# A change to a kernel

A Trainium2 kernel in Tile for eight cores. Each change is traced through the code before it is run; then its result is given, and at the end why.

## The inputs

From the reference program:

~~~python
D_MODEL = 2048
BATCH = 1
SEQ = 256
DEPTH = 1
CHUNK = 64
PLE_DIM = 256
ATT_HEAD_DIM = 64
ATT_HEADS = D_MODEL // ATT_HEAD_DIM
ATT_KV_HEADS = ATT_HEADS // 8
WINDOW = 128
WIN_CHUNKS = WINDOW // CHUNK
ROPE_THETA = 10000.0
ATT_WIDTH = ATT_HEADS * ATT_HEAD_DIM
ATT_KV_WIDTH = ATT_KV_HEADS * ATT_HEAD_DIM
DN_KEY_DIM = 128
DN_VAL_DIM = 128
DN_HEADS = D_MODEL // DN_VAL_DIM
DN_QK_WIDTH = DN_HEADS * DN_KEY_DIM
DN_V_WIDTH = DN_HEADS * DN_VAL_DIM
DN_CONV_CH = 2 * DN_QK_WIDTH + DN_V_WIDTH
CONV_WIDTH = 4
D_FF = ((8 * D_MODEL + 3 * 256 - 1) // (3 * 256)) * 256
IN_SPLITS = (ATT_WIDTH, ATT_KV_WIDTH, ATT_KV_WIDTH, DN_QK_WIDTH, DN_QK_WIDTH, DN_V_WIDTH,
             DN_V_WIDTH, DN_HEADS, DN_HEADS, D_MODEL, D_MODEL)
IN_IS_VALUE = (False, False, True, False, False, True, False, False, False, False, False)
IN_WIDTH = sum(IN_SPLITS)
LN_EPS = 1e-5
RMS_EPS = 1e-6
L2_EPS = 1e-6
DEEPNORM_ALPHA = (2.0 * DEPTH) ** 0.25
~~~

The reference program's inputs, by name, type and shape, before any split over the cores:

~~~text
x: bfloat16 [1, 256, 2048]
p: bfloat16 [1, 1, 256, 256]
w_in: bfloat16 [1, 2048, 14880]
b_in: bfloat16 [1, 14880]
att_sinks: bfloat16 [1, 32]
dn_conv_w: bfloat16 [1, 4, 6144]
dn_a_log: bfloat16 [1, 16]
dn_dt_bias: bfloat16 [1, 16]
dn_norm_g: bfloat16 [1, 128]
w_br_att: bfloat16 [1, 2048, 2048]
w_br_dn: bfloat16 [1, 2048, 2048]
w_out: bfloat16 [1, 2048, 2048]
ln_mix_g: bfloat16 [1, 2048]
ln_mix_b: bfloat16 [1, 2048]
w_ffn_gate: bfloat16 [1, 2048, 5632]
w_ffn_up: bfloat16 [1, 2048, 5632]
w_ffn_down: bfloat16 [1, 5632, 2048]
w_ple_gate: bfloat16 [1, 2048, 2048]
b_ple_gate: bfloat16 [1, 2048]
w_ple_proj: bfloat16 [1, 256, 2048]
ln_ffn_g: bfloat16 [1, 2048]
ln_ffn_b: bfloat16 [1, 2048]
~~~

## The kernel

This version passes the check below. Parts that the changes do not touch are left out, as marked.

~~~python
from contextlib import ExitStack
import ml_dtypes
import numpy as np
import concourse.bass as bass
from concourse import mybir
from concourse.kernels.custom_comms.operand import get_peer_info
from concourse.libnrt import PhysicalAddress, logical_to_physical_core_id
F32 = mybir.dt.float32
BF = mybir.dt.bfloat16
ALU = mybir.AluOpType
AF = mybir.ActivationFunctionType
AX = mybir.AxisListType
ALPHA = 2.0**0.25
ROWS = ((0, 32), (32, 64), (64, 128))
C8 = ("core_a", "core_b", "hbm")
AQ, AK, AV, DQ, DK, DV, DZ, DB, DA, GA, GB = (
    0, 2048, 2304, 2560, 4608, 6656, 8704, 10752, 10768, 10784, 12832)
def input_shard_spec():
    return {
        "att_sinks": (None, C8),
        "dn_a_log": (None, C8),
        "dn_dt_bias": (None, C8),
# ... lines 23 to 34 left out
CB = {}
# ... lines 36 to 38 left out
    def put(name, a):
        a = np.asarray(a, np.float32)
        full = np.zeros((128, a.shape[1]), np.float32)
        if a.shape[0] == 64:
            a = np.concatenate([a, a], axis=0)
        full[: a.shape[0]] = a
        CB[name] = (sum(p.shape[1] for p in parts), a.shape[0], a.shape[1])
        parts.append(full)
# ... lines 47 to 75 left out
def kernel(tc, ins, outs):
    with ExitStack() as es:
        _kernel(tc, ins, outs, es)
def _kernel(tc, ins, outs, es_):
# ... lines 80 to 89 left out
    V, A, P, PE = nc.vector, nc.scalar, nc.gpsimd, nc.tensor
    def bc(ap, shape):
        return ap.to_broadcast(shape)
# ... lines 93 to 97 left out
    def PS(shape, dt=F32, tag="a"):
        return pp.tile(shape, dt, name="ps" + tag, tag=tag, bufs={"c": 4, "f": 2, "a": 2}[tag])
    def S(shape, dt, name):
        return sp.tile(shape, dt, name=name)
    bA = gp.tile([128, 4096], BF, name="bA")
    G = gp.tile([128, 12288], BF, name="G")
    st_g = gp.tile([128, 2, 256], BF, name="st_g")
    fs_g = [gp.tile([128, 8 * (t + 1), 2], F32, name="fs_g%d" % t) for t in range(2)]
    kv_g = gp.tile([128, 8, 128], BF, name="kv_g")
    ba_g = gp.tile([32, 256], F32, name="ba_g")
# ... lines 108 to 119 left out
    def scratch(i, dt, parts, a):
        v = G[0:parts, 8192 + i * 512:8192 + (i + 1) * 512]
        if dt == F32:
            v = v.bitcast(F32)
        return v.rearrange("p (a b) -> p a b", a=a)
    def scratch2(i):
        return G[:, 4096 + i * 256:4096 + (i + 1) * 256].rearrange("p (a b) -> p a b", a=4)
    si = iter(cc.sems)
    def gather(dst, src, pat="R p f -> S p R f"):
        sem = next(si)
        inc = cc.remote_dma_broadcast_einops(dst, src, remote_sem=sem, repeat=pat)
        cc.wait_inc(sem, inc, acquire=[dst])
    def send(sem, dst, src, pat="R p f -> S p R f"):
        return cc.remote_dma_broadcast_einops(dst, src, remote_sem=sem, repeat=pat)
# ... lines 134 to 149 left out
    def E(shape, dt, name, tag=None, bufs=None):
        kw = {} if tag is None else dict(tag=tag, bufs=bufs or 1)
        return ea_.tile(shape, dt, name=name, **kw)
    ci = S([128, 320], BF, "ci")
    A.dma_start(out=ci[:], in_=ci_d[:, :])
# ... lines 155 to 158 left out
    wft = wp.tile([128, 16, 2, 256], BF, name="wft")
# ... lines 160 to 170 left out
    def C(name):
        o, p, n = CB[name]
        return cb[:p, o:o + n]
# ... lines 174 to 179 left out
    A.dma_start(out=rows1[0:8, :], in_=b_in[0, DQ:DB].rearrange("(s c) -> s c", s=4)[:, bass.ds(o256, 256)].rearrange("s (j c) -> s j c", j=2))
    A.dma_start(out=rows1[8:32, :],
                in_=ins["dn_conv_w"][0].rearrange("t (s c) -> (t s) c", s=3)[:, bass.ds(o256, 256)].rearrange("a (j c) -> a j c", j=2))
    bbias = S([32, 1], BF, "bbias")
    A.dma_start(out=bbias[:], in_=b_in[0, DB:DB + 32].rearrange("(p o) -> p o", o=1), allow_slow_non_contiguous=True)
    alog = S([128, 2], BF, "alog")
    A.dma_start(out=alog[:], in_=ins["dn_a_log"][:, :].to_broadcast([128, 2]))
    dtb = S([128, 2], BF, "dtb")
    A.dma_start(out=dtb[:], in_=ins["dn_dt_bias"][:, :].to_broadcast([128, 2]))
# ... lines 189 to 216 left out
    def wtile(cols, name):
        return wp.tile([128, 16, cols], BF, name=name, tag="w8", bufs=9)
    def wload(t, src, c0, n, pieces=1):
        r = src.rearrange("(k p) c -> p k c", p=128)
        st = 16 // pieces
        for i in range(pieces):
            nc.sync.dma_start(out=t[:, i * st:(i + 1) * st, c0:c0 + n], in_=r[:, i * st:(i + 1) * st, :])
    def wcols(base, n, mul=None):
        off = base + (o256 if mul is None else mul)
        return w_in[:, bass.ds(off, n)]
    wba = wp.tile([128, 16, 32], BF, name="wba")
    wdk = wtile(256, "wdk")
    def wpiece(t, src, n, st):
        r = src.rearrange("(k p) c -> p k c", p=128)
        return nc.sync.dma_start(out=t[:, n * st:(n + 1) * st, :], in_=r[:, n * st:(n + 1) * st, :])
    def chain(prev, fn):
        with tc.issue_after(prev.ins):
            return fn()
# ... lines 235 to 245 left out
    def projF(w, pair, after):
        ps = PS([128, 2, 256], tag="f")
        for j in range(pair):
            for k in range(16):
                with tc.issue_after((after[0] if j * 16 + k < 24 else after[1]).ins):
                    i_ = PE.matmul(ps[:, j, :], lhsT=w[:, k, j * 128:(j + 1) * 128], rhs=xT[:, k, :],
                              start=(k == 0), stop=(k == 15))
        p_last.append(i_)
        return ps
    bao = E([32, 32], F32, "bao")
    xTo = wft[:, 12].rearrange("p z b -> p (z b)").rearrange("p (k t) -> p k t", k=16)
    def ba_mm(after):
        V.tensor_copy(xTo, xT[:, :, bass.ds(pid * 32, 32)])
        bat = PS([32, 32])
        with tc.issue_after(after.ins):
            for k in range(16):
                i_ = PE.matmul(bat[:], lhsT=wba[:, k, :], rhs=xTo[:, k, :], start=(k == 0), stop=(k == 15))
        A.activation(bao[:], bat[:], AF.Identity, bias=bbf[:])
        gather(ba_g[:].rearrange("p (r f) -> p r f", r=8), bao[:])
        return i_
    def ba_stage():
        bap = PS([128, 4, 32])
        for h in range(2):
            for c in range(4):
                with tc.issue_after(k_i.ins):
                    bap_i = PE.matmul(bap[hp[h], c, :], lhsT=ba_g[:, c * 64:(c + 1) * 64], rhs=cf[0:32, 128:160], start=True, stop=True)
        for z in (1, 0):
            for h in range(2):
                V.tensor_copy(bal[hp[h], z], bap[hp[h], :, bass.ds(pid * 2 + (h + 16 * z), 1)].rearrange("p c o -> p (c o)"))
        return bap_i
# ... lines 276 to 280 left out
    def M(i):
        return sm[:, i, :]
    def MB(i, n):
        return bc(sm[:, i, :].unsqueeze(2), [128, 4, n])
# ... lines 285 to 322 left out
    def conv_fin(acc, dst):
        th = E([128, 2, 256], F32, "th", "th", 1)
        A.activation(th[:], acc[:], AF.Tanh, scale=0.5)
        V.scalar_tensor_tensor(out=dst[:], in0=th[:], scalar=1.0, in1=acc[:], op0=ALU.add, op1=ALU.mult)
# ... lines 327 to 333 left out
    def k_mm(ks):
        for k in ks:
            for j in range(2):
                i_ = PE.matmul(kps[:, j, :], lhsT=wdk[:, k, j * 128:(j + 1) * 128], rhs=xT[:, k, :],
                               start=(k == 0 and j == 0), stop=(k == 15), skip_group_check=True)
        return i_
# ... lines 340 to 353 left out
    with tc.issue_after(ld.ins):
        wkv = wp.tile([128, 16, 128], BF, name="wkv")
# ... lines 356 to 379 left out
    A.activation(M(2), M(1), AF.Exp, scale=-1.0)
# ... lines 381 to 405 left out
    D = E([128, 4, 64], F32, "D")
# ... lines 407 to 416 left out
                PE.matmul(ssk[hp[h], c:c + 1], lhsT=sq[:, h, c * 64:(c + 1) * 64], rhs=ones[:, 0:1], start=True, stop=True)
    V.tensor_scalar(out=M(7), in0=ssk[:], scalar1=4e-6, scalar2=None, op0=ALU.add)
    V.reciprocal(M(8), M(7))
    V.tensor_scalar(out=M(9), in0=M(6), scalar1=1.0, scalar2=0.5, op0=ALU.add, op1=ALU.mult)
    V.tensor_tensor(out=M(10), in0=M(9), in1=M(8), op=ALU.mult)
    V.tensor_tensor(out=D[:], in0=D[:], in1=MB(10, 64), op=ALU.mult)
    gk = PS([128, 4, 64], tag="c")
    for h in range(2):
        for c in range(4):
            cs = slice(c * 64, (c + 1) * 64)
            PE.matmul(gk[hp[h], c, :], lhsT=ck[:, h, cs], rhs=ck[:, h, cs], start=True, stop=True)
    def tokT(src, dst):
        tpp = PS([128, 4, 128])
        for h in range(2):
            for c in range(4):
                i_ = PE.matmul(tpp[hp[h], c, :], lhsT=src[:, h, c * 64:(c + 1) * 64], rhs=ident, start=True, stop=True)
        A.copy(dst, tpp[:])
        return i_
    kT = scratch(2, BF, 128, 4)
    kT_i = tokT(ck, kT)
    N = E([128, 4, 64], BF, "N", "NP", 1)
    V.tensor_tensor(out=N[:], in0=gk[:], in1=D[:], op=ALU.mult)
    Nb = {}
    for n_, b in enumerate((1, 2, 4, 8, 16, 32)):
        Nb[b] = scratch2(n_)
        (V if b <= 2 else P).tensor_tensor(out=Nb[b], in0=N[:], in1=bc(C("mask%d" % b).unsqueeze(1), [128, 4, 64]), op=ALU.mult)
    def XTt(nm):
        return E([128, 4, 64], BF, nm, nm, 2)
    def mm8(ps, l, r):
        for h in range(2):
            for c in range(4):
                i_ = PE.matmul(ps[hp[h], c, :], lhsT=l[hp[h], c, :], rhs=r(h, c), start=True, stop=True)
        return i_
    X_ = XTt("X")
    X_is = []
    X0_i = V.tensor_tensor(out=X_[:], in0=bc(idd.unsqueeze(1), [128, 4, 64]), in1=Nb[1], op=ALU.subtract)
    X_is.append(X0_i)
    tps = PS([128, 4, 64], tag="c")
    mm8(tps, X_, lambda h, c: idd[hp[h], :])
    T_ = XTt("T")
    A.copy(T_[:], tps[:])
    for b in (2, 4, 8, 16, 32):
        zp = PS([128, 4, 64], tag="c")
        mm8(zp, Nb[b], lambda h, c: T_[hp[h], c, :])
        Z = E([128, 4, 64], BF, "Z", "Z", 2)
        A.copy(Z[:], zp[:])
        if b < 32:
            tp_ = PS([128, 4, 64], tag="c")
            mm8(tp_, X_, lambda h, c: Z[hp[h], c, :])
            T2 = XTt("T")
            V.tensor_tensor(out=T2[:], in0=T_[:], in1=tp_[:], op=ALU.subtract)
        xp = PS([128, 4, 64], tag="c")
        xp_i = mm8(xp, Z, lambda h, c: X_[hp[h], c, :])
        X2 = XTt("X")
        X_is.append(V.tensor_tensor(out=X2[:], in0=X_[:], in1=xp[:], op=ALU.subtract))
        X_, T_ = X2, T2
    V.tensor_scalar(out=M(11), in0=M(7), scalar1=0.25, scalar2=None, op0=ALU.mult)
    V.tensor_tensor(out=M(13), in0=M(10), in1=eg[:, 4:8], op=ALU.mult)
    kd = E([128, 4, 128], BF, "kd")
    kTe = scratch(4, BF, 128, 4)
    P.tensor_tensor(out=kTe, in0=kT, in1=bc(eg[:, 0:4].unsqueeze(2), [128, 4, 128]), op=ALU.mult)
    P.tensor_tensor(out=M(12), in0=M(11), in1=half[:], op=ALU.pow)
    P.tensor_tensor(out=kd[:], in0=kT, in1=MB(13, 128), op=ALU.mult)
    P.tensor_tensor(out=D[:], in0=D[:], in1=bc(U.unsqueeze(1), [128, 4, 64]), op=ALU.mult)
    vacc = conv_pool(wdv, 2, (bap_i, kT_i), lambda o, i, c: A.mul(o, i, c), (0, 0, 1, 1, 2, 2))
    conv_fin(vacc, cv)
    vT = scratch(3, BF, 128, 4)
    tokT(cv, vT)
    vTs = scratch(5, BF, 128, 4)
    P.tensor_tensor(out=vTs, in0=vT, in1=MB(12, 128), op=ALU.mult)
    qacc = conv_pool(wdq, 0, (p_last[0], p_last[0]),
                     lambda o, i, c: P.tensor_scalar(out=o, in0=i, scalar1=c, scalar2=None, op0=ALU.mult), (4, 4, 4, 5, 5, 5))
    egr = E([128, 8, 64], BF, "egr")
    for h in range(2):
        erp = PS([128, 4, 64])
        with tc.issue_after(xp_i.ins):
            PE.matmul(erp[:].rearrange("p a b -> p (a b)"), lhsT=ones_f[hp[h], :], rhs=gU[hp[h]].rearrange("p a b -> p (a b)"), start=True, stop=True)
        A.activation(egr[:, 4 * h:4 * h + 4, :], erp[:], AF.Exp)
    u = E([128, 4, 128], BF, "u")
    nw = E([128, 4, 128], BF, "nw")
    wpz = PS([128, 4, 128], tag="c")
    up = PS([128, 4, 128], tag="c")
    mm8(wpz, X_, lambda h, c: kTe[hp[h], c, :])
    mm8(up, X_, lambda h, c: vTs[hp[h], c, :])
    A.mul(nw[:], wpz[:], -1.0)
    A.copy(u[:], up[:])
    Mt = E([128, 4, 128], BF, "Mt")
    Qe = E([128, 6, 64], BF, "Qe")
    Sf = E([128, 2, 128], F32, "Sf")
    Sb = E([128, 3, 2, 128], BF, "Sb")
    s1 = [PS([128, 3, 128], tag="c") for _ in range(2)]
    sps = [PS([128, 2, 128], tag="c") for _ in range(2)]
    for h in range(2):
        PE.matmul(s1[h][:, 0, :], lhsT=kd[hp[h], 0, :], rhs=u[hp[h], 0, :], start=True, stop=True)
        for c in (1, 2):
            PE.matmul(s1[h][:, c, :], lhsT=nw[hp[h], c, :], rhs=kd[hp[h], c, :], start=True, stop=True)
    for h in range(2):
        for c in (1, 2):
            PE.matmul(sps[h][:, c - 1, :], lhsT=kd[hp[h], c, :], rhs=u[hp[h], c, :], start=(c == 1), stop=False, skip_group_check=True)
    for h in range(2):
        A.copy(Sb[:, 0, h, :], s1[h][:, 0, :])
        A.copy(Mt[:, h:4:2, :], s1[h][:, 1:3, :])
    conv_fin(qacc, cq)
    pr2 = S([128, 44], F32, "pr2")
    tp = PS([128, 128], BF)
    pr2_i = PE.transpose(tp[:], rows2[:], ident)
    V.tensor_copy(pr2[:, 0:40], tp[:, 0:40])
    for z in range(2):
        V.tensor_copy(pr2[:, 40 + 2 * z:42 + 2 * z], pr2[:, bass.ds(pid * 2 + (8 + 16 * z), 2)])
    def flat(t):
        return t[:].rearrange("p a b -> p (a b)")
    pskv = PS([128, 128], tag="f")
    for k in range(16):
        kv_i = PE.matmul(pskv[:], lhsT=wkv[:, k, :], rhs=xTh[:, k, :], start=(k == 0), stop=(k == 15))
    kvh = E([128, 128], BF, "kvh")
    A.copy(kvh[:], pskv[:])
    wbra = wtile(256, "wbra")
    A.copy(wbra[0:1, 0, 0:1], kvh[0:1, 127:128])
    ld = wpiece(wbra, ins["w_br_att"][0], 0, 16)
    wbrd = wtile(256, "wbrd")
    ld = chain(ld, lambda: wpiece(wbrd, ins["w_br_dn"][0], 0, 16))
    wpp = wp.tile([128, 2, 256], BF, name="wpp")
    pls = S([128, 2, 256], BF, "pls")
    wout = wtile(256, "wout")
    ld = chain(ld, lambda: wpiece(wout, ins["w_out"][0], 0, 16))
    bpg = S([128, 256], BF, "bpg")
    lng = S([128, 256], BF, "lng")
    lnb = S([128, 256], BF, "lnb")
    wfg, wfu = ins["w_ffn_gate"][0], ins["w_ffn_up"][0]
    ld = chain(ld, lambda: nc.sync.dma_start(out=wpp[:], in_=ins["w_ple_proj"][0].rearrange("(k p) c -> p k c", p=128)))
    ld = chain(ld, lambda: nc.sync.dma_start(out=pls[:], in_=ins["p"][0, 0].rearrange("(t p) c -> p t c", p=128)))
    wg01 = wtile(256, "wg01")
    ld = chain(ld, lambda: wpiece(wg01, wfg[:, 0:256], 0, 16))
    wu01 = wtile(256, "wu01")
    ld = chain(ld, lambda: wpiece(wu01, wfu[:, 0:256], 0, 16))
    gather(kv_g[:], kvh[:])
    kvb = E([128, 256], BF, "kvb")
    kvb_i = V.tensor_scalar(out=kvb[:].rearrange("p (a b) -> p a b", a=2), in0=kv_g[:, bass.ds((pid // 2) * 2, 2), :], scalar1=pr2[:, 2:3], scalar2=None, op0=ALU.add)
    zbb = S([128, 4], F32, "zbb")
    V.tensor_scalar(out=zbb[:, 0:2], in0=pr1[:, 6:8], scalar1=0.5, scalar2=None, op0=ALU.mult)
    V.tensor_scalar(out=zbb[:, 2:4], in0=pr1[:, 6:8], scalar1=pr2[:, 7:8], scalar2=None, op0=ALU.mult)
    zps = PS([128, 2, 256], tag="f")
    def z_proj(j, ks, after):
        with tc.issue_after(after.ins):
            for k in ks:
                i_ = PE.matmul(zps[:, j, :], lhsT=wdz[:, k, j * 128:(j + 1) * 128], rhs=xT[:, k, :], start=(k == 0), stop=(k == 15))
        return i_
    zp_i = z_proj(0, range(16), kv_i)
    zp_i = z_proj(1, range(4), zp_i)
    for h in range(2):
        with tc.issue_after(zp_i.ins):
            sp1_i = PE.matmul(sps[h][:, 0, :], lhsT=Mt[:, h, :], rhs=Sb[:, 0, h, :], start=False, stop=True, skip_group_check=True)
    A.copy(Sf[:, 0, :], s1[0][:, 0, :])
    A.copy(Sf[:, 1, :], s1[1][:, 0, :])
    for h in range(2):
        V.scalar_tensor_tensor(out=Sb[:, 1, h, :], in0=Sf[:, h, :], scalar=dch[:, h * 4 + 1:h * 4 + 2], in1=sps[h][:, 0, :], op0=ALU.mult, op1=ALU.add)
    for h in range(2):
        V.scalar_tensor_tensor(out=Sf[:, h, :], in0=Sf[:, h, :], scalar=dch[:, h * 4 + 1:h * 4 + 2], in1=sps[h][:, 0, :], op0=ALU.mult, op1=ALU.add)
    sqq = E([128, 2, 256], BF, "sqq")
    A.activation(sqq[:], cq[:], AF.Square, scale=float(np.sqrt(4e-6 * 128)))
    kq = PS([128, 4, 64])
    for h in range(2):
        for c in range(4):
            cs = slice(c * 64, (c + 1) * 64)
            with tc.issue_after(sp1_i.ins):
                kq_i = PE.matmul(kq[hp[h], c, :], lhsT=ck[:, h, cs], rhs=cq[:, h, cs], start=True, stop=True)
    PT = E([128, 4, 64], BF, "PT", "NP", 1)
    V.tensor_tensor(out=PT[:], in0=kq[:], in1=D[:], op=ALU.mult)
    qd = E([128, 2, 4, 64], BF, "qd")
    P.tensor_tensor(out=qd[:].rearrange("p h c t -> p (h c) t"), in0=cq[:].rearrange("p h (c t) -> p (h c) t", c=4), in1=egr[:], op=ALU.mult)
    z_proj(1, range(4, 8), kq_i)
    qp = [PS([128, 3, 64]) for _ in range(2)]
    ops = [PS([128, 256], tag="c") for _ in range(2)]
    for h in range(2):
        for c in (1, 2, 3):
            PE.matmul(qp[h][:, c - 1, :], lhsT=nw[hp[h], c, :], rhs=PT[hp[h], c, :], start=True, stop=True)
    for h in range(2):
        for c in range(4):
            PE.matmul(ops[h][:, c * 64:c * 64 + 64], lhsT=u[hp[h], c, :], rhs=PT[hp[h], c, :], start=(c == 0), stop=False, skip_group_check=True)
    for h in range(2):
        with tc.issue_after(kvb_i.ins):
            V.tensor_tensor(out=Qe[:, h:6:2, :], in0=qp[h][:], in1=qd[:, h, 1:4, :], op=ALU.add)
    for h in range(2):
        with tc.issue_after(kq_i.ins):
            sp_i = PE.matmul(sps[h][:, 1, :], lhsT=Mt[:, 2 + h, :], rhs=Sb[:, 1, h, :], start=False, stop=True, skip_group_check=True)
    for h in range(2):
        V.scalar_tensor_tensor(out=Sb[:, 2, h, :], in0=Sf[:, h, :], scalar=dch[:, h * 4 + 2:h * 4 + 3], in1=sps[h][:, 1, :], op0=ALU.mult, op1=ALU.add)
    z_proj(1, range(8, 16), sp_i)
    zb = E([128, 2, 256], F32, "zb")
    zt = E([128, 2, 256], F32, "zt", "th", 1)
    for j in range(2):
        A.activation(zt[:, j, :], zps[:, j, :], AF.Tanh, scale=0.5, bias=zbb[:, j:j + 1])
        zb_i = A.activation(zb[:, j, :], zps[:, j, :], AF.Identity, scale=pr2[:, 7:8], bias=zbb[:, 2 + j:3 + j])
    zg = E([128, 2, 256], F32, "zg")
    with tc.issue_after(kvb_i.ins):
        V.scalar_tensor_tensor(out=zg[:], in0=zt[:], scalar=1.0, in1=zb[:], op0=ALU.add, op1=ALU.mult)
    with tc.issue_after(zb_i.ins):
        lnexp_i = A.preload_act_table_set("natural_log_exp_and_others")
    krp = PS([128, 2, 256])
    PE.matmul(krp[:, 0, :], lhsT=C("dupi"), rhs=kvb[:], start=True, stop=True)
    kr_i = PE.matmul(krp[:, 1, :], lhsT=C("dupp"), rhs=kvb[:], start=True, stop=True)
    vps = PS([128, 3, 128], BF)
    for wi in range(3):
        PE.transpose(vps[:, wi, :], kvb[:, wi * 64:wi * 64 + 128], ident)
    vw = E([128, 3, 64], BF, "vw")
    A.copy(vw[:], vps[:, :, 64:128])
    kr = E([128, 256], BF, "kr")
    t1 = G[:, 8192:8704].rearrange("p (a b) -> p a b", a=2)
    t2 = G[:, 11264:11776].rearrange("p (a b) -> p a b", a=2)
    t3 = G[:, 11776:12288].rearrange("p (a b) -> p a b", a=2)
    co = CB["cos"][0]
    V.tensor_tensor(out=t3, in0=krp[:], in1=cb[:, co:co + 512].rearrange("p (a b) -> p a b", a=2), op=ALU.mult)
    V.tensor_tensor(out=kr[:], in0=t3[:, 0], in1=t3[:, 1], op=ALU.add)
    psq = PS([128, 2, 256], tag="f")
    def q_proj(j, after):
        with tc.issue_after(after.ins):
            for k in range(16):
                i_ = PE.matmul(psq[:, j, :], lhsT=waq[:, k, j * 128:(j + 1) * 128], rhs=xT[:, k, :], start=(k == 0), stop=(k == 15))
        return i_
    q0_i = q_proj(0, kr_i)
    mine_dn = S([128, 2, 256], BF, "mine_dn")
    osq = E([128, 2, 256], BF, "osq")
    for h in range(2):
        for c in (1, 2, 3):
            qe_i = PE.matmul(ops[h][:, c * 64:c * 64 + 64], lhsT=Sb[:, c - 1, h, :], rhs=Qe[:, (c - 1) * 2 + h, :], start=False, stop=True, skip_group_check=True)
        osq_i = A.activation(osq[:, h], ops[h][:], AF.Square, scale=float(np.sqrt(4.0 / 128)))
    q_proj(1, qe_i)
    qs = E([128, 2, 256], BF, "qs")
    sinkf = E([128, 2], F32, "sinkf")
    for hh in range(2):
        V.tensor_copy(sinkf[hp[hh], :], sink[hp[hh], hh:4:2])
    mine_att = S([128, 2, 256], BF, "mine_att")
    scps, nms, sms, pbs = [], [], [], []
    def q_stage(j):
        A.activation(qs[:, j, :], psq[:, j, :], AF.Identity, bias=pr2[:, j:j + 1])
        V.tensor_tensor(out=t1[:, j], in0=qs[:, j], in1=C("cos"), op=ALU.mult)
        rp = PS([128, 256])
        PE.matmul(rp[:], lhsT=C("perm"), rhs=qs[:, j], start=True, stop=True)
        V.tensor_tensor(out=t2[:, j], in0=rp[:], in1=C("sin"), op=ALU.mult)
        for hh in range(2):
            ps_ = slice(hh * 64, hh * 64 + 64)
            V.tensor_tensor(out=qbd[ps_, j, :, hh, :], in0=t1[ps_, j].rearrange("p (c t) -> p c t", c=4),
                            in1=t2[ps_, j].rearrange("p (c t) -> p c t", c=4), op=ALU.add)
        scp = PS([128, 4, 128], tag="c")
        for c in range(4):
            k0 = max(0, (c - 1) * 64)
            n = 64 if c == 0 else 128
            PE.matmul(scp[:, c, 0:n], lhsT=qbd[:, j, c].rearrange("p a b -> p (a b)"), rhs=kr[:, k0:k0 + n], start=True, stop=True)
        scps.append(scp)
        mx = E([128, 4], F32, "mx%d" % j)
        V.tensor_reduce(out=mx[:, 1:4], in_=scp[:, 1:4, :], axis=AX.X, op=ALU.max)
        V.tensor_reduce(out=mx[:, 0:1], in_=scp[:, 0, 0:64], axis=AX.X, op=ALU.max)
        nm = E([128, 4], F32, "nm%d" % j)
        V.tensor_scalar(out=nm[:], in0=mx[:], scalar1=0.125, scalar2=sinkf[:, j:j + 1], op0=ALU.mult, op1=ALU.max)
        V.tensor_scalar(out=nm[:], in0=nm[:], scalar1=-1.0, scalar2=None, op0=ALU.mult)
        nms.append(nm)
    q_stage(0)
    rp = PS([128, 2, 256])
    PE.matmul(rp[:], lhsT=ones, rhs=osq[:], start=True, stop=False)
    rp_i = PE.matmul(rp[:], lhsT=ones, rhs=sqq[:], start=False, stop=True)
    rs = E([128, 2, 256], F32, "rs")
    with tc.issue_after(lnexp_i.ins):
        A.activation(rs[:], rp[:], AF.Ln, bias=eps2[:, 0:1])
        dn_i = A.activation(rs[:], rs[:], AF.Exp, scale=-0.5)
    V.tensor_tensor(out=rs[:], in0=rs[:], in1=zg[:], op=ALU.mult)
    for h in range(2):
        V.tensor_tensor(out=mine_dn[:, h], in0=rs[:, h], in1=ops[h][:], op=ALU.mult)
    gather(dn_g, flat(mine_dn))
    q_stage(1)
    def gated(dst, src, gate, eng=P):
        (A.copy if eng is A else eng.tensor_copy)(dst[0:gate.shape[0], 0, 0:1], gate)
        nc.sync.dma_start(out=dst, in_=src.rearrange("(k p) c -> p k c", p=128))
    wft0 = lambda a, b: (wft[:, a:b, 0], wfg[a * 128:b * 128, 448:704])
    wft1 = lambda a, b: (wft[:, a:b, 1], wfu[a * 128:b * 128, 448:704])
    gated(*wft1(0, 10), mine_dn[:, 1, 255:256])
    wu23 = wtile(256, "wu23")
    wu23p = lambda a, b: (wu23[:, a:b], wfu[a * 128:b * 128, 256:512])
    for j in range(2):
        es = E([128, 4, 128], F32, "es", "f2", 2)
        sume = E([128, 4], F32, "sume%d" % j)
        esk = E([128, 4], F32, "esk%d" % j)
        A.activation(esk[:], nms[j][:], AF.Exp, bias=sinkf[:, j:j + 1])
        for c in range(4):
            n = 64 if c == 0 else 128
            es_i = A.activation(es[:, c, 0:n], scps[j][:, c, 0:n], AF.Exp, scale=0.125, bias=nms[j][:, c:c + 1], accum_out=sume[:, c:c + 1])
        V.tensor_tensor(out=sume[:], in0=sume[:], in1=esk[:], op=ALU.add)
        V.reciprocal(sume[:], sume[:])
        pb = E([128, 4, 128], BF, "pb", "pb", 2)
        P.memset(pb[:, 0, 64:128], 0.0)
        for c in range(4):
            n = 64 if c == 0 else 128
            V.tensor_scalar(out=pb[:, c, 0:n], in0=es[:, c, 0:n], scalar1=sume[:, c:c + 1], scalar2=None, op0=ALU.mult)
        pbs.append(pb)
    op_ = PS([128, 2, 256], tag="c")
    for j in range(2):
        pT = E([128, 4, 128], BF, "pT", "pT", 2)
        ptp = PS([128, 4, 128], BF)
        for c in range(4):
            PE.transpose(ptp[:, c, :], pbs[j][:, c, :], ident)
        pT_i = A.copy(pT[:], ptp[:])
        for c in range(4):
            for hh in range(2):
                PE.matmul(op_[hh * 64:hh * 64 + 64, j, c * 64:(c + 1) * 64], lhsT=vw[:, max(0, c - 1), :],
                          rhs=pT[:, c, hh * 64:hh * 64 + 64], start=True, stop=True)
        V.tensor_copy(mine_att[:, j], op_[:, j])
    gather(bA_att, flat(mine_att))
    gts = []
    hb = S([128, 4], F32, "hb")
    V.tensor_scalar(out=hb[:], in0=pr2[:, 3:7], scalar1=0.5, scalar2=None, op0=ALU.mult)
    def merge_gate(gi, w):
        gps = PS([128, 2, 256], tag="f")
        for j in range(2):
            with (tc.issue_after(rp_i.ins) if (gi, j) != (0, 0) else ExitStack()):
                for k in range(16):
                    PE.matmul(gps[:, j, :], lhsT=w[:, k, j * 128:(j + 1) * 128], rhs=xT[:, k, :], start=(k == 0), stop=(k == 15))
        gt = S([128, 2, 256], F32, "gt%d" % gi)
        for j in range(2):
            with tc.issue_after(dn_i.ins), tc.issue_after(pT_i.ins):
                i_ = A.activation(gt[:, j, :], gps[:, j, :], AF.Tanh, scale=0.5, bias=hb[:, gi * 2 + j:gi * 2 + j + 1])
        gts.append(gt)
        return i_
    gated(*wft1(10, 16), mine_att[:, 1, 255:256])
    gated(*wft0(0, 16), mine_att[:, 1, 255:256])
    merge_gate(0, wga)
    gt_i = merge_gate(1, wgb)
    xoT = S([128, 2, 256], BF, "xoT")
    P.tensor_copy(xoT[:], xT[:, bass.ds(pid * 2, 2), :])
    ep_ctx.__exit__(None, None, None)
    lt_ = enter(tc.sbuf_pool(name="late", bufs=1, reuse_waits="tile"))
    def L(shape, dt, name, tag=None, bufs=None):
        kw = {} if tag is None else dict(tag=tag, bufs=bufs or 1)
        return lt_.tile(shape, dt, name=name, **kw)
    eps4 = 4e-5
    cinv = 1.0 / (2 * ALPHA)
    epsf = L([128, 1], F32, "epsf")
    P.memset(epsf[:], 1e-5 / ALPHA**2)
    dum = L([128, 2], F32, "dum")
    with tc.issue_after(gt_i.ins):
        ln1_i = A.preload_act_table_set("natural_log_exp_and_others")
    eps4t = L([128, 1], F32, "eps4t")
    P.memset(eps4t[:], eps4)
    mact = [L([128, 768], BF, "mact0"), L([128, 768], BF, "mact1")]
    for m_ in mact:
        P.memset(m_[64:128, 640:768], 0.0)
    def contract(wt, src, tag):
        ps = [PS([128, 128], tag=tag[j]) for j in range(2)] if len(tag) == 2 else PS([128, 2, 128], tag=tag)
        for j in range(2):
            for k in range(16):
                i_ = PE.matmul(ps[j][:] if len(tag) == 2 else ps[:, j, :], lhsT=wt[:, k, j * 128:(j + 1) * 128],
                               rhs=src(k), start=(k == 0), stop=(k == 15))
        return ps, i_
    m2 = L([128, 2, 256], F32, "m2")
    for hf in range(2):
        ts = slice(hf * 128, hf * 128 + 128)
        ydp, _ = contract(wbrd, lambda k: dn_g[:, k // 2, (k % 2) * 256 + hf * 128:(k % 2) * 256 + hf * 128 + 128], "c")
        V.scalar_tensor_tensor(out=m2[:, :, ts], in0=gts[1][:, :, ts], scalar=1.0, in1=ydp[:], op0=ALU.add, op1=ALU.mult)
    for hf in range(2):
        ts = slice(hf * 128, hf * 128 + 128)
        yap, y_i = contract(wbra, lambda k: bA_att[:, k // 2, (k % 2) * 256 + hf * 128:(k % 2) * 256 + hf * 128 + 128], "fc")
        m1 = L([128, 2, 128], F32, "m1", "m1", 2)
        mer = L([128, 2, 128], BF, "mer", "mer", 2)
        for j in range(2):
            V.scalar_tensor_tensor(out=m1[:, j], in0=gts[0][:, j, ts], scalar=1.0, in1=yap[j][:], op0=ALU.add, op1=ALU.mult)
            mer_i = V.tensor_tensor(out=mer[:, j], in0=m1[:, j], in1=m2[:, j, ts], op=ALU.add)
            gather(merb[:, hf, :, j * 128:(j + 1) * 128], mer[:, j])
    with tc.issue_after(mer_i.ins):
        V.tensor_copy(wft[:, :, 1, 0:64], wft[:, :, 1, 192:256])
    zm = L([128, 2, 2, 128], BF, "zm")
    hT = L([128, 16, 256], BF, "hT")
    ho = L([128, 2, 256], BF, "ho")
    rstd, mean, sth = [], [], []
    zmm_i = []
    korder = list(range(0, 16, 2)) + list(range(1, 16, 2))
    def z_mm(hf):
        res = []
        res = [PS([128, 128], tag="fc"[j]) for j in range(2)]
        for par in range(2):
            for j in range(2):
                for k in range(par, 16, 2):
                    i_ = PE.matmul(res[j][:], lhsT=wout[:, k, j * 128:(j + 1) * 128], rhs=merb[:, hf, k // 2, (k % 2) * 128:(k % 2 + 1) * 128],
                                   start=(k == 0), stop=(k == 15))
                if par:
                    zmm_i.append(i_)
        return res
    def z_out(hf, mxp):
        ts = slice(hf * 128, hf * 128 + 128)
        for j in range(2):
            V.scalar_tensor_tensor(out=zm[:, hf, j], in0=xoT[:, j, ts], scalar=2 * ALPHA, in1=mxp[j][:], op0=ALU.mult, op1=ALU.add)
            if hf == 0:
                gather(zb_g[hf][:, :, j * 128:(j + 1) * 128], zm[:, hf, j])
        if hf:
            gather(zb_g[hf], zm[:, hf].rearrange("p a b -> p (a b)"))
    st_sem, st_inc = next(si), []
    def st_stage(hf, after=None, pafter=None):
        zsq = L([128, 2, 128], BF, "zsq", "zsq", 2)
        for j in range(2):
            A.activation(zsq[:, j], zm[:, hf, j], AF.Square)
        stp = PS([128, 256])
        with (tc.issue_after(pafter.ins) if pafter else ExitStack()):
            for j in range(2):
                PE.matmul(stp[:, 0:128], lhsT=ones, rhs=zm[:, hf, j], start=(j == 0), stop=(j == 1))
            for j in range(2):
                PE.matmul(stp[:, 128:256], lhsT=ones, rhs=zsq[:, j], start=(j == 0), stop=(j == 1))
        sh = L([2, 256], BF, "sh%d" % hf)
        sth.append(L([2, 256], BF, "sth%d" % hf))
        with (tc.issue_after(after.ins) if after else ExitStack()):
            A.copy(sh[:], stp[0:2, :])
            i_ = V.scalar_tensor_tensor(out=sth[hf][:], in0=sh[:], scalar=hl[:], in1=stp[0:2, :], op0=ALU.mult, op1=ALU.add)
        st_inc.append(send(st_sem, st_g[0:16, hf], sth[hf][:], "R p f -> S (R p) f"))
        if hf:
            cc.wait_inc(st_sem, sum(st_inc), acquire=[st_g[0:16]])
        return i_
    def ln_stats():
        rep = PS([128, 2, 2, 128])
        i_ = PE.matmul(rep[:].rearrange("p h a b -> p (h a b)"), lhsT=ones, rhs=st_g[:].rearrange("p h a -> p (h a)"), start=True, stop=True)
        msq = L([128, 2, 128], F32, "msq")
        var = L([128, 2, 128], F32, "var")
        r_ = L([128, 2, 128], F32, "rstd")
        m_ = L([128, 2, 128], F32, "mean")
        with tc.issue_after(ln1_i.ins):
            A.activation(msq[:], rep[:, :, 0], AF.Square, scale=1.0 / 2048)
        V.tensor_scalar(out=m_[:], in0=rep[:, :, 0], scalar1=1.0 / 2048, scalar2=None, op0=ALU.mult)
        V.scalar_tensor_tensor(out=var[:], in0=rep[:, :, 1], scalar=1.0 / 2048, in1=msq[:], op0=ALU.mult, op1=ALU.subtract)
        V.tensor_scalar(out=var[:], in0=var[:], scalar1=0.0, scalar2=None, op0=ALU.max)
        A.activation(var[:], var[:], AF.Ln, bias=eps4t[:])
        e_i = A.activation(r_[:], var[:], AF.Exp, scale=-0.5)
        for hf in range(2):
            rstd.append(r_[:, hf])
            mean.append(m_[:, hf])
        return i_, e_i
    def jv(t):
        return t.unsqueeze(1).to_broadcast([128, 2, 128])
    def norm_a(src, hf, e=V):
        a = L([128, 2, 128], F32, "lna", "lna", 4)
        i_ = e.tensor_tensor(out=a[:], in0=src.rearrange("p (j t) -> p j t", j=2), in1=jv(mean[hf]), op=ALU.subtract)
        return a, i_
    def norm_b(a, dst, hf, grow, brow, engs):
        V.tensor_tensor(out=a[:], in0=a[:], in1=jv(rstd[hf]), op=ALU.mult)
        for j in range(2):
            d = dst[:, j, hf * 128:(hf + 1) * 128]
            gs, bs = pr2[:, grow + j:grow + j + 1], pr2[:, brow + j:brow + j + 1]
            if engs[j] is A:
                i_ = A.activation(d, a[:, j, :], AF.Identity, scale=gs, bias=bs)
            else:
                i_ = P.tensor_scalar(out=d, in0=a[:, j, :], scalar1=gs, scalar2=bs, op0=ALU.mult, op1=ALU.add)
        return i_
    def norm_all(hf, engs):
        for r in range(8):
            i_ = norm_b(norm_a(zb_g[hf][:, r, :], hf)[0], hT[:, 2 * r:2 * r + 2, :], hf, 8 + 2 * r, 24 + 2 * r, engs(r))
            if engs(r)[1] is P:
                last = i_
        return last
    ptp2 = PS([128, 2, 256], BF)
    for j in range(2):
        for t in range(2):
            PE.transpose(ptp2[:, j, t * 128:(t + 1) * 128], pls[:, t, j * 128:(j + 1) * 128], ident)
    plT = S([128, 2, 256], BF, "plT")
    with tc.issue_after(pT_i.ins):
        A.copy(plT[:], ptp2[:])
    plp = PS([128, 2, 256])
    for t in range(2):
        for k in range(2):
            with tc.issue_after(y_i.ins):
                PE.matmul(plp[:, t, :], lhsT=plT[:, k, t * 128:(t + 1) * 128], rhs=wpp[:, k, :],
                          start=(k == 0), stop=(k == 1))
    ppj = S([128, 2, 256], F32, "ppj")
    A.mul(ppj[:], plp[:], 1.0 / (2 * ALPHA))
    z_out(0, z_mm(0))
    gated(*wu23p(0, 4), zm[:, 0, 1, 127:128], A)
    mx1 = z_mm(1)
    z_out(1, mx1)
    gated(*wu23p(4, 10), zm[:, 1, 1, 127:128], A)
    zgT = L([128, 16, 130], BF, "zgT")
    V.tensor_copy(zgT[:, :, 128], pr2[:, 8:24])
    V.tensor_copy(zgT[:, :, 129], pr2[:, 24:40])
    def zg(k):
        return V.tensor_scalar(out=zgT[:, k, 0:128], in0=zb_g[0][:, k // 2, (k % 2) * 128:(k % 2 + 1) * 128],
                               scalar1=pr2[:, 8 + k:9 + k], scalar2=None, op0=ALU.mult)
    ko = list(range(0, 16, 2)) + list(range(1, 16, 2))
    for k in ko[:5]:
        zg_i = zg(k)
    wg23 = wtile(256, "wg23")
    def pair_out(v, dst):
        v4 = v.rearrange("p (t z) f -> p t z f", t=2)
        th = L([128, 2, 128], F32, "fth", "fth", 2)
        A.activation(th[:], v4[:, :, 0, :], AF.Tanh, scale=0.5)
        s_ = L([128, 2, 128], F32, "fs", "fs", 2)
        V.scalar_tensor_tensor(out=s_[:], in0=th[:], scalar=1.0, in1=v4[:, :, 0, :], op0=ALU.add, op1=ALU.mult)
        V.scalar_tensor_tensor(out=dst.rearrange("p (a b) -> p a b", a=2), in0=s_[:], scalar=cinv, in1=v4[:, :, 1, :], op0=ALU.mult, op1=ALU.mult)
    def last_out(v, dst):
        ub = L([64, 128], F32, "ub", "ub", 2)
        A.copy(ub[:], v[64:128, 2, :])
        g2 = v[:, 0:3:2, :]
        th = L([128, 2, 128], F32, "fth", "fth", 2)
        A.activation(th[:], g2, AF.Tanh, scale=0.5)
        s_ = L([128, 2, 128], F32, "fs", "fs", 2)
        V.scalar_tensor_tensor(out=s_[:], in0=th[:], scalar=1.0, in1=g2, op0=ALU.add, op1=ALU.mult)
        V.scalar_tensor_tensor(out=dst[:, 0:128], in0=s_[:, 0, :], scalar=cinv, in1=v[:, 1, :], op0=ALU.mult, op1=ALU.mult)
        V.scalar_tensor_tensor(out=dst[0:64, 128:256], in0=s_[0:64, 1, :], scalar=cinv, in1=ub[:], op0=ALU.mult, op1=ALU.mult)
    def tl(w, c0):
        return lambda k: w[:, k, c0:c0 + 128]
    lg, lu = [tl(wg01, 0), tl(wg01, 128), tl(wg23, 0), tl(wg23, 128)], [tl(wu01, 0), tl(wu01, 128), tl(wu23, 0), tl(wu23, 128)]
    lg.append(lambda k: wft[:, k, 0, 64:192])
    lu.append(lambda k: wft[:, k, 1, 64:192])
    lh = lambda k: wft[:, k].rearrange("p z c -> p (z c)")[:, 192:320]
    hb_ = [PS([128, 512], tag="c") for _ in range(4)]
    hbank = [t[:, 0:390].rearrange("p (s c) -> p s c", s=3) for t in hb_]
    pass1 = [(0, 0, lg[0]), (0, 1, lu[0]), (0, 2, lg[1]), (1, 0, lu[1]), (1, 1, lg[4]), (1, 2, lu[4]), (2, 0, lh)]
    pass2 = [(2, 1, lg[2]), (2, 2, lu[2]), (3, 0, lg[3]), (3, 1, lu[3])]
    fresh = set()
    def h0(ks, lst):
        for k in ks:
            for b, sl, w in lst:
                i_ = PE.matmul(hbank[b][:, sl, :], lhsT=w(k), rhs=zgT[:, k, :], start=(b not in fresh), stop=(k == 15), skip_group_check=True)
                fresh.add(b)
        return i_
    st_stage(0, zg_i, zmm_i[3])
    h_i = h0(ko[:2], pass1)
    st_i = st_stage(1, zg_i, h_i)
    gated(*wu23p(10, 16), sth[1][0:1, 255:256], A)
    for n in (0, 8):
        gated(wg23[:, n:n + 8], wfg[n * 128:n * 128 + 1024, 256:512], sth[1][0:1, 255:256], A)
    with tc.issue_after(st_i.ins):
        for k in ko[5:]:
            zg(k)
    h0(ko[2:8], pass1)
    rep1_i, e1_i = ln_stats()
    nb0 = L([128, 128], F32, "nb0")
    V.scalar_tensor_tensor(out=nb0[:], in0=mean[0], scalar=-1.0, in1=rstd[0], op0=ALU.mult, op1=ALU.mult)
    with tc.issue_after(e1_i.ins):
        tanh_i = A.preload_act_table_set("exp_and_others")
    wpg = wtile(256, "wpg")
    A.copy(wpg[0:1, 0, 0:1], sth[1][0:1, 255:256])
    nc.sync.dma_start(out=wpg[:], in_=ins["w_ple_gate"][0].rearrange("(k p) c -> p k c", p=128))
    wdr = ins["w_ffn_down"][0].rearrange("(r f) c -> r f c", r=8)
    wd4h = wp.tile([128, 2, 8, 256], BF, name="wd4h", tag="w8", bufs=9)
    wdl = []
    for js in ((0, 1), (2, 3)):
        w = wp.tile([128, 2, 8, 256], BF, name="wd%d" % js[0], tag="w8", bufs=9)
        for n, j in enumerate(js):
            A.copy(w[0:1, n, 0, 0:1], sth[1][0:1, 255:256])
            nc.sync.dma_start(out=w[:, n], in_=wdr[:, j * 128:(j + 1) * 128].rearrange("r p c -> p r c"))
            wdl.append(w[:, n])
    A.copy(wd4h[0:1, 0, 0, 0:1], sth[1][0:1, 255:256])
    nc.sync.dma_start(out=wd4h[:, 0], in_=wdr[:, 512:640].rearrange("r p c -> p r c"))
    for e in range(2):
        A.copy(wd4h[e * 64:e * 64 + 1, 1, 0, 0:1], sth[1][0:1, 255:256])
        nc.sync.dma_start(out=wd4h[e * 64:e * 64 + 64, 1, 0:4], in_=wdr[e:8:2, 640:704].rearrange("r p c -> p r c"))
    wdl.append(wd4h[:, 0])
    for t_, src_ in ((bpg, ins["b_ple_gate"]), (lng, ins["ln_ffn_g"]), (lnb, ins["ln_ffn_b"])):
        A.copy(t_[0:1, 0:1], sth[1][0:1, 255:256])
        nc.sync.dma_start(out=t_[:], in_=src_[:, :].to_broadcast([128, 256]))
    with tc.issue_after(rep1_i.ins):
        h0(ko[8:], pass1)
        h0(ko, pass2)
    with tc.issue_after(tanh_i.ins):
        h1_i = norm_all(1, lambda r: (A, P if r < 5 else A))
    gwb = L([128, 4, 3, 2], F32, "gwb")
    def fix(b, n):
        V.tensor_copy(gwb[:, b, 0:n], hbank[b][:, 0:n, 128:130])
        corr = L([128, 3, 128], F32, "corr", "corr", 2)
        for i in range(n):
            if b < 2:
                with tc.issue_after(h1_i.ins):
                    P.tensor_scalar(out=corr[:, i], in0=nb0[:], scalar1=gwb[:, b, i, 0:1], scalar2=gwb[:, b, i, 1:2], op0=ALU.mult, op1=ALU.add)
            else:
                A.activation(corr[:, i], nb0[:], AF.Identity, scale=gwb[:, b, i, 0:1], bias=gwb[:, b, i, 1:2])
        v = hbank[b][:, 0:n, 0:128]
        V.tensor_tensor(out=v, in0=v, in1=rstd[0].unsqueeze(1).to_broadcast([128, n, 128]), op=ALU.mult)
        V.tensor_tensor(out=v, in0=v, in1=corr[:, 0:n], op=ALU.add)
    th_l = []
    def one_out(g, u, dst):
        n = g.shape[0]
        th = L([128, 128], F32, "oth", "oth", 2)
        th_l.append(A.activation(th[0:n], g, AF.Tanh, scale=0.5))
        s_ = L([128, 128], F32, "os", "os", 2)
        V.scalar_tensor_tensor(out=s_[0:n], in0=th[0:n], scalar=1.0, in1=g, op0=ALU.add, op1=ALU.mult)
        return V.scalar_tensor_tensor(out=dst, in0=s_[0:n], scalar=cinv, in1=u, op0=ALU.mult, op1=ALU.mult)
    for b in range(4):
        fix(b, 3 if b < 3 else 2)
    def hs(b, sl):
        return hbank[b][:, sl, 0:128]
    one_out(hs(0, 0), hs(0, 1), mact[0][:, 0:128])
    one_out(hs(0, 2), hs(1, 0), mact[0][:, 128:256])
    one_out(hs(1, 1), hs(1, 2), mact[0][:, 512:640])
    ub0 = L([64, 128], F32, "ub", "ub", 2)
    A.copy(ub0[:], hbank[2][64:128, 0, 0:128])
    one_out(hbank[2][0:64, 0, 0:128], ub0[:], mact[0][0:64, 640:768])
    one_out(hs(2, 1), hs(2, 2), mact[0][:, 256:384])
    act_i = one_out(hs(3, 0), hs(3, 1), mact[0][:, 384:512])
    gather(act0, mact[0][:])
    with tc.issue_after(act_i.ins), tc.issue_after(th_l[-1].ins):
        norm_all(0, lambda r: (A, P))
        for hf in range(2):
            norm_b(norm_a(zm[:, hf].rearrange("p a b -> p (a b)"), hf)[0], ho[:], hf, 40, 42, (A, P))
    g1 = [(lg[0], lu[0], lg[1], lu[1]), (lg[2], lu[2], lg[3], lu[3]), (lg[4], lu[4], lh)]
    a1_sem, a1_inc = next(si), 0
    for grp in range(3):
        bank = PS([128, 4, 128], tag="f" if grp < 2 else "c")
        for n, w in enumerate(g1[grp]):
            for k in range(16):
                PE.matmul(bank[:, n, :], lhsT=w(k), rhs=hT[:, k, 128:256], start=(n == 0 and k == 0), stop=(k == 15), skip_group_check=True)
        (pair_out if grp < 2 else last_out)(bank[:], mact[1][:, grp * 256:(grp + 1) * 256])
        a1_inc += send(a1_sem, act1[grp], mact[1][:, grp * 256:(grp + 1) * 256])
    cc.wait_inc(a1_sem, a1_inc, acquire=act1)
    ple = [L([128, 256], F32, "ple%d" % t) for t in range(2)]
    def ple_gate(t):
        pgp = PS([128, 256])
        for k in range(16):
            PE.matmul(pgp[:], lhsT=hT[:, k, t * 128:(t + 1) * 128], rhs=wpg[:, k, :], start=(k == 0), stop=(k == 15))
        pth = L([128, 256], F32, "pth%d" % t)
        V.tensor_tensor(out=pth[:], in0=pgp[:], in1=bpg[:], op=ALU.add)
        i_ = A.activation(pth[:], pth[:], AF.Tanh, scale=0.5)
        V.scalar_tensor_tensor(out=ple[t][:], in0=pth[:], scalar=1.0, in1=ppj[:, t], op0=ALU.add, op1=ALU.mult)
        return i_
    def down(t):
        a5p = a5ps[t]
        parts = []
        for f in range(5):
            for r in range(8):
                a_ = act0[:, r, f * 128:(f + 1) * 128] if t == 0 else act1[f // 2][:, r, (f % 2) * 128:(f % 2 + 1) * 128]
                parts.append((a_, wdl[f][:, r, :]))
        for r in range(4):
            parts.append((a5p[:, r], wd4h[:, 1, r, :]))
        res = []
        for cols in ([(0, 256)] if t == 0 else [(0, 128), (128, 256)]):
            c0, c1 = cols
            dps = PS([128, c1 - c0], tag="c")
            for n, (a_, w_) in enumerate(parts):
                PE.matmul(dps[:], lhsT=a_, rhs=w_[:, c0:c1], start=(n == 0), stop=False, skip_group_check=True)
            for j in range(c0 // 128, c1 // 128):
                i_ = PE.matmul(dps[:, j * 128 - c0:(j + 1) * 128 - c0], lhsT=ho[:, j, t * 128:(t + 1) * 128], rhs=ident,
                               start=False, stop=True, skip_group_check=True)
            res.append((c0, c1, dps))
        return res, i_
    def final(t, res):
        nh = len(res)
        yf = L([128, 256], F32, "yf%d" % t)
        fst = L([128, nh, 2], F32, "fst%d" % t)
# ... lines 1056 to 1103 left out
~~~

## The check

Each version is built for the chip and then run in the instruction-level simulator with its race detector on. The run must end, and the outputs must be finite and agree with the reference within bounds. A version can fail by a data race, a semaphore race, a deadlock, NaN or inf, wrong values, a read of memory that it has not written, or a refusal by the build. The simulator fills memory that was never written with NaN and refuses most reads of bytes that still belong to an earlier tile. Tile gives a tile its slot at its first write; tiles of one tag take their slots in the order in which the code first writes them, while other ready work may be reordered; a deadlock over slots is found when the kernel is built. The race detector takes semaphore waits and drains, with what follows from them, as order. Queue order serves between TensorE's matmuls and transposes, except in the row-tile case below; on another engine it does not order a compute instruction's write after an earlier compute instruction's read, whatever the distance. It also counts as data races, when nothing orders them, two engines on one PSUM bank and 32-partition quadrant, reads included; two matmuls from different row tiles of one tiling mode into one bank and quadrant; and two Pool instructions in which different Q7 cores both read or both write the same 16 partitions, the cores being counted from each operand's start partition. A wait on an engine's compute instruction covers its earlier compute instructions. Most reads of SBUF or PSUM bytes last written under another tensor's name are refused, padding included.

## Change 1, to the kernel above

~~~diff
--- before.py
+++ after.py
@@ -584,7 +584,7 @@
     V.tensor_tensor(out=PT[:], in0=kq[:], in1=D[:], op=ALU.mult)
     qd = E([128, 2, 4, 64], BF, "qd")
     P.tensor_tensor(out=qd[:].rearrange("p h c t -> p (h c) t"), in0=cq[:].rearrange("p h (c t) -> p (h c) t", c=4), in1=egr[:], op=ALU.mult)
-    z_proj(1, range(4, 8), kq_i)
+    z_proj(1, range(4, 11), kq_i)
     qp = [PS([128, 3, 64]) for _ in range(2)]
     ops = [PS([128, 256], tag="c") for _ in range(2)]
     for h in range(2):
@@ -601,7 +601,7 @@
             sp_i = PE.matmul(sps[h][:, 1, :], lhsT=Mt[:, 2 + h, :], rhs=Sb[:, 1, h, :], start=False, stop=True, skip_group_check=True)
     for h in range(2):
         V.scalar_tensor_tensor(out=Sb[:, 2, h, :], in0=Sf[:, h, :], scalar=dch[:, h * 4 + 2:h * 4 + 3], in1=sps[h][:, 1, :], op0=ALU.mult, op1=ALU.add)
-    z_proj(1, range(8, 16), sp_i)
+    z_proj(1, range(11, 16), sp_i)
     zb = E([128, 2, 256], F32, "zb")
     zt = E([128, 2, 256], F32, "zt", "th", 1)
     for j in range(2):
@@ -735,7 +735,7 @@
                 i_ = A.activation(gt[:, j, :], gps[:, j, :], AF.Tanh, scale=0.5, bias=hb[:, gi * 2 + j:gi * 2 + j + 1])
         gts.append(gt)
         return i_
-    gated(*wft1(10, 16), mine_att[:, 1, 255:256])
+    gated(*wft1(10, 14), mine_att[:, 1, 255:256])
     gated(*wft0(0, 16), mine_att[:, 1, 255:256])
     merge_gate(0, wga)
     gt_i = merge_gate(1, wgb)
@@ -882,6 +882,7 @@
     ppj = S([128, 2, 256], F32, "ppj")
     A.mul(ppj[:], plp[:], 1.0 / (2 * ALPHA))
     z_out(0, z_mm(0))
+    gated(*wft1(14, 16), zm[:, 0, 1, 127:128], A)
     gated(*wu23p(0, 4), zm[:, 0, 1, 127:128], A)
     mx1 = z_mm(1)
     z_out(1, mx1)
~~~

### Trace

1. The hunks in order.
 - Hunk 1: `z_proj(1, range(4, 8), kq_i)` becomes `range(4, 11)`. It touches `zps[:, 1, :]` (tag "f"), `wdz`, `xT`.
 - Hunk 2: `z_proj(1, range(8, 16), sp_i)` becomes `range(11, 16)`, same operands.
 - Hunk 3: `gated(*wft1(10, 16), ...)` becomes `wft1(10, 14)`, so `wft[:, 14:16, 1]` is no longer loaded there.
 - Hunk 4: a new `gated(*wft1(14, 16), zm[:, 0, 1, 127:128], A)` follows `z_out(0, z_mm(0))`. It touches `wft[:, 14:16, 1]` and rows 1792 to 2048 of `wfu[..., 448:704]`.

2. Hunks 1 and 2: is a k lost or doubled? For j=1 the calls give 0..3, then 4..10, then 11..15, which is 16 matmuls. `start=(k == 0)` fires in the first call and `stop=(k == 15)` in the last. The sum for j=0 is complete before j=1 begins, so the j=1 clear of the shared 2 KiB bank costs it nothing.

3. Do the moved matmuls upset another group or a tile slot? k=8..10 now sit before the `qp` and `ops` matmuls, and they write only `zps`, whose bank is its own. They wait behind `kq_i`, an earlier TensorE instruction. The second call still follows `sp_i`, and the activations read `zps` after it in the code. No first write of a tile moves, so no tag changes order. The Trainium skill's page "TensorE: Matmul & The Clock Gate" has matmuls start and complete in program order, which keeps the sum intact.

4. Hunk 4, operands: `gated` does `A.copy(dst[0:128, 0, 0:1], gate)`, since `gate` has 128 partitions. `dst` is [128, 2, 256] bf16, and the source rearranges 256 rows into k=2, p=128, c=256. Shapes agree. The scalar engine writes SBUF bf16, which is legal. `zm[:, 0, 1, 127]` has been written by the j=1 pass of `z_out(0, ...)`. The DMA follows the copy through the overlapping byte. This part closes.

5. Who reads `wft[:, 14:16, 1]`, and when in the code? Two kinds of readers are printed.
 - `lu.append(lambda k: wft[:, k, 1, 64:192])` and `lh`, flattened columns 192:320, both first used in `h0`, after the new load.
 - `V.tensor_copy(wft[:, :, 1, 0:64], wft[:, :, 1, 192:256])` under `tc.issue_after(mer_i.ins)`. It stands just after the `mer` loop, before `z_mm` is even defined.

6. Does that copy still come after all 16 rows are loaded? Before the change, `wft1(0, 10)` and `wft1(10, 16)` both preceded it. Now `wft1(0, 10)` and `wft1(10, 14)` precede it, and rows 14 and 15 come at `z_out(0, ...)`. Tile derives dependencies from traced order: for row 13 the copy waits on the load; for rows 14 and 15 the load waits on the copy. Scheduling freedom cannot reverse this, so it is no race but a fixed order.

7. What does the copy read in rows 14 and 15, columns 192:256? The printed writers of `wft` before it are `xTo`, which is `wft[:, 12]` only, `wft1(0, 10)`, `wft1(10, 14)`, and `wft0(0, 16)`, which fills z=0 only. None reaches `wft[:, 14:16, 1]`. Per partition, 2 rows of 64 elements are read with no printed writer. Lines left out (`conv_pool` among them) might use these rows as scratch; that cannot be settled here.

8. What follows if those rows did hold something finite? The new DMA writes all 256 columns of z=1 for rows 14 and 15, over what the copy put in 0:64. Columns 0:64 then hold `wfu` columns 448:512. For k=0, a middle row 8 and row 13, `lh` gets gate 640:704 beside up 640:704; for k=14 and 15 its second half is up 448:512. `hbank[2][64:128, 0]` and the third group of pass 1 would sum two wrong row blocks out of 16. So the result is wrong in any case, with NaN in the overwritten bytes not reaching `lh`.

9. Other effects of the later load: row 14 and 15 columns 64:192 arrive correctly for `lu[4]`, before `h0`. No semaphore from `cc.sems` and no tag "w8" slot is affected.

10. Weighing: hunks 1 and 2 hold. The moved load falls behind the copy that needs it. The earliest fault on the printed lines is the copy's read of unwritten bytes, met before the mixed weights in `lh` could show. Should a hidden line have written rows 14 and 15, wrong values would remain. The forecast is a read of memory never written.

Verdict before the run: it reads memory that it has not written, or goes out of bounds (chance of passing: 3 in 100).

### Result

The version read memory that it had not written, or went out of bounds.

~~~text
concourse.bass_interp.WorkerFailure: Worker process crashed during simulation: 1 (exit code 1), 2 (exit code 1), 3 (exit code 1), 4 (exit code 1), 6 (exit code 1), 7 (exit code 1), 8 (exit code 1)
Worker 1 raised RuntimeError: Attempt to read data for sbuf tensor wft_132 (id: 17) accessed memory that's partially uninitialized
(The other workers' errors are in this exception's `raised`, and on stderr.)
~~~

## Trying a fix

Step 7 found this: the message's tensor wft_132 is `wft`, and "partially uninitialized" fits rows 14 and 15, z=1, columns 192:256, read before their load. The id 17 and the worker numbers add nothing. Each row needs its copy after its load, as step 8 shows for `lh`.

~~~diff
--- before.py
+++ after.py
@@ -781,5 +781,5 @@
             gather(merb[:, hf, :, j * 128:(j + 1) * 128], mer[:, j])
     with tc.issue_after(mer_i.ins):
-        V.tensor_copy(wft[:, :, 1, 0:64], wft[:, :, 1, 192:256])
+        V.tensor_copy(wft[:, 0:14, 1, 0:64], wft[:, 0:14, 1, 192:256])
     zm = L([128, 2, 2, 128], BF, "zm")
     hT = L([128, 16, 256], BF, "hT")
@@ -941,4 +941,5 @@
         for k in ko[5:]:
             zg(k)
+        V.tensor_copy(wft[:, 14:16, 1, 0:64], wft[:, 14:16, 1, 192:256])
     h0(ko[2:8], pass1)
     rep1_i, e1_i = ln_stats()
~~~

The first copy now reads only the 14 loaded rows. The other 2 are copied after their load and before `h0(ko[2:8], pass1)`, the first reader of row 14; row 15 is read later still. The load depends only on `zm` of half 0, so a vector wait on it closes no cycle. No tile, slot or semaphore is added. The remaining risk is a second fault hidden behind the stopped run, which looks small. Chance of passing: 92 in 100.

The patched version passed the check.

The pass confirms that copying rows 0:14 first and rows 14:16 after their load cures the fault; nothing was run on a chip. All four hunks of the change stay. The patch gives up one thing: the single copy becomes two, and the second holds the vector queue until the load of rows 14 and 15 has landed. In the patched version the two `z_proj` hunks passed together with the rest, so that run did not test them alone.

## Why change 1 failed

Tile keeps traced order: a load that stands after a copy over the same bytes waits for that copy, so the copy cannot see what the load brings. Before the change `wft1(0, 10)` and `wft1(10, 16)` both stood ahead of it, which protected all 16 rows.

A chip would be harmed (not run): the late load also overwrites columns 0:64 of rows 14 and 15, so in the up half of `lh` two of the 16 terms of each sum take wrong weights.

The trace in hindsight. Step 6 decided it, by placing the load of rows 14 and 15 after the copy, and step 7 counted the elements with no printed writer, 2 rows of 64 in each partition, which the printed code confirms. Step 8's columns recount correctly, but its "third group of pass 1" fits the third entry of `g1`; in the list `pass1` the weight `lh` is the last entry, which is `hbank[2][:, 0]` itself.

Step 7 left open whether hidden lines had written those rows; the result settles that some bytes read were unwritten. The run stopped before the wrong weights of step 8 could show. The patched version does not have them, since its second copy follows the load and comes before the first matmul that reads row 14. Steps 2 and 3 closed the `z_proj` split, and the patched version passed with it in place.

To carry over. When part of a tile's load is moved later, look between the old and the new place for any instruction that reads or writes the moved bytes: a read there will not see what the load brings, and the late load will overwrite what was written there.
